# A change to a kernel

A Trainium2 kernel in Tile. Each change is traced through the code before it is run; then its result is given, and at the end why.

## The inputs

From the reference program:

~~~python
D_MODEL = 1024
BATCH = 1
SEQ = 1024
DEPTH = 1
DEC_BATCH = 1
DEC_SEQ = 1024
PAST_LEN = 128
HEAD_DIM = 64
N_HEADS = 8
N_KV = 2
GROUP = N_HEADS // N_KV
ATT_WIDTH = N_HEADS * HEAD_DIM
KV_WIDTH = N_KV * HEAD_DIM
GM_HEADS = 8
GM_HD = 64
GM_WIDTH = GM_HEADS * GM_HD
MIX_WIDTH = ATT_WIDTH + GM_WIDTH
IN_WIDTH = ATT_WIDTH + 2 * KV_WIDTH + 2 * GM_WIDTH
BLK = 128
WINDOW = 128
CHUNK = 128
N_BUCKETS = 32
MAX_DIST = 128
D_FF = int(math.ceil(8 * D_MODEL / 3 / 256) * 256)
EPS = 1e-6
NEG = -1e30
kernel_name = "hymba_style_window_gqa_gmlp_encoder"
_drawn_inputs = setup_inputs
def setup_inputs(seed: int = 0) -> dict:
    key = jax.random.key(seed)
    ks = jax.random.split(key, 20)
    f = jnp.float32
    nrm = lambda k, shape, s: jax.random.normal(k, shape, f) * s
    L = DEPTH
    return {
        "x_prompt": nrm(ks[0], (BATCH, SEQ, D_MODEL), 1.0),
        "x_sample": nrm(ks[1], (DEC_BATCH, DEC_SEQ, D_MODEL), 1.0),
        "rel_bias_table": nrm(ks[2], (N_BUCKETS, N_HEADS), 0.5),
        "norm1": 1.0 + nrm(ks[3], (L, D_MODEL), 0.05),
        "w_in": nrm(ks[4], (L, D_MODEL, IN_WIDTH), D_MODEL ** -0.5),
        "q_gain": 1.0 + nrm(ks[5], (L, HEAD_DIM), 0.05),
        "k_gain": 1.0 + nrm(ks[6], (L, HEAD_DIM), 0.05),
        "sink": nrm(ks[7], (L, N_HEADS), 0.5),
        "v_gain": 1.0 + nrm(ks[8], (L, GM_WIDTH), 0.05),
        "w_s": nrm(ks[9], (L, GM_HEADS, CHUNK, CHUNK), CHUNK ** -0.5),
        "b_s": 1.0 + nrm(ks[10], (L, GM_HEADS, CHUNK), 0.1),
        "attn_out_gain": 1.0 + nrm(ks[11], (L, ATT_WIDTH), 0.05),
        "gmlp_out_gain": 1.0 + nrm(ks[12], (L, GM_WIDTH), 0.05),
        "w_o": nrm(ks[13], (L, MIX_WIDTH, D_MODEL), MIX_WIDTH ** -0.5),
        "norm2": 1.0 + nrm(ks[14], (L, D_MODEL), 0.05),
        "w_gate": nrm(ks[15], (L, D_MODEL, D_FF), D_MODEL ** -0.5),
        "w_up": nrm(ks[16], (L, D_MODEL, D_FF), D_MODEL ** -0.5),
        "w_down": nrm(ks[17], (L, D_FF, D_MODEL), D_FF ** -0.5),
    }
def setup_inputs(seed=0):
    import zlib
    import numpy as np
    out = dict(_drawn_inputs(seed))
    spreads = {}
    factors = {'sink': 64.0, 'v_gain': 3.129, 'b_s': 3.565}
    for name, (base, spread) in spreads.items():
        noise = np.random.default_rng([zlib.crc32(name.encode()), seed]).standard_normal(out[name].shape)
        drawn = base * np.exp(spread * noise) if base else spread * noise
        out[name] = __import__('jax').numpy.asarray(drawn.astype(out[name].dtype))
    for name, factor in factors.items():
        out[name] = (out[name] * factor).astype(out[name].dtype)
    return out
~~~

## The kernel

This version passes the check below.

~~~python
import math
from contextlib import ExitStack
import concourse.bass as bass
import concourse.tile as tile
from concourse import mybir
from concourse.masks import make_identity
from concourse._compat import with_exitstack
F32 = mybir.dt.float32
F32R = mybir.dt.float32r
F16 = mybir.dt.float16
AF = mybir.ActivationFunctionType
ALU = mybir.AluOpType
AX = mybir.AxisListType
P = 128
D = 1024
KD = D // P
NT = 16
TS = 8
NH = 8
NKV = 2
HD = 64
AW = 512
GW = 512
NF = 22
EPS = 1e-6
NEG = -1e30
SQRT_2_PI = math.sqrt(2.0 / math.pi)
GROUP = 4
FG = 2
@with_exitstack
def kernel_body(
    ctx: ExitStack,
    tc: tile.TileContext,
    xn: bass.AP,
    xT: bass.AP,
    w_in: bass.AP,
    w_o: bass.AP,
    wg: bass.AP,
    wu: bass.AP,
    wd: bass.AP,
    wsT: bass.AP,
    bsT: bass.AP,
    g1: bass.AP,
    go: bass.AP,
    n2: bass.AP,
    qg2: bass.AP,
    kg2: bass.AP,
    sink: bass.AP,
    vg: bass.AP,
    tab: bass.AP,
    onehot: bass.AP,
    out: bass.AP,
):
    nc = tc.nc
    cp = ctx.enter_context(tc.tile_pool(name="cp", bufs=1))
    sm = ctx.enter_context(tc.tile_pool(name="sm", bufs=4))
    big = ctx.enter_context(tc.tile_pool(name="big", bufs=4))
    k4p = ctx.enter_context(tc.tile_pool(name="k4p", bufs=1))
    psm = ctx.enter_context(tc.tile_pool(name="psm", bufs=4, space=bass.MemoryType.PSUM))
    psx = ctx.enter_context(tc.tile_pool(name="psx", bufs=4, space=bass.MemoryType.PSUM))
    dr = ctx.enter_context(tc.tile_pool(name="dr", bufs=1, space=bass.MemoryType.DRAM))
    slots = {"L": 10, "M": 8, "XL": 3, "XN": 3, "S": 11}
    def k4(tag, name, shape=(P, D), dt=F32):
        return k4p.tile(list(shape), dt, tag=tag, name=name, bufs=slots[tag])
    def h16(name, shape=(P, KD, 512), dt=F32R):
        return big.tile(list(shape), dt, tag="h16", name=name)
    def small(name, w, bufs=2, dt=F32):
        return sm.tile([P, w], dt, tag=f"s_{name}", name=name, bufs=bufs)
    def mm(name, shape):
        return psm.tile(list(shape), F32, tag="mm", name=name)
    def xx(name, shape):
        return psx.tile(list(shape), F32, tag="xx", name=name)
    def split(hi, lo, src):
        nc.scalar.copy(hi, src)
        nc.vector.tensor_sub(lo, src, hi.bitcast(F32))
    def split_gain(hi, lo, src, gain):
        nc.scalar.mul(hi, src, gain)
        nc.vector.scalar_tensor_tensor(lo, src, gain, hi.bitcast(F32), ALU.mult, ALU.subtract)
    load = nc.sync.dma_start
    store = nc.sync.dma_start
    ident = cp.tile([P, P], F32, name="ident")
    make_identity(nc, ident)
    nhalf = cp.tile([P, 16], F32, name="nhalf")
    nc.gpsimd.memset(nhalf, -0.5)
    phalf = cp.tile([P, 2], F32, name="phalf")
    nc.gpsimd.memset(phalf, 0.5)
    ones = k4("S", "ones", (P, P))
    nc.gpsimd.memset(ones, 1.0)
    def const(name, shape, src):
        t = cp.tile(list(shape), F32, name=name)
        nc.scalar.dma_start(t, src)
        return t
    g1s = const("g1s", [P, KD], g1)
    qgs = const("qgs", [P, 1], qg2)
    kgs = const("kgs", [P, 1], kg2)
    sks = const("sks", [P, NH], sink.to_broadcast([P, NH]))
    gos = const("gos", [P, KD], go)
    bss = const("bss", [P, NH], bsT)
    qg8 = cp.tile([P, 1], F32, name="qg8")
    nc.vector.tensor_scalar_mul(qg8, qgs, 1.0 / math.sqrt(HD))
    def rsqrt_mean(name, ms, w, eps):
        t = small(name + "_e", w)
        nc.vector.tensor_scalar_add(t, ms, eps)
        r = small(name + "_r", w)
        nc.gpsimd.tensor_tensor(r, t, nhalf[:, :w], ALU.pow)
        return r
    mix_a = [dr.tile([P, AW], F32, name=f"mix_a{t}") for t in range(NT)]
    mix_g = [dr.tile([P, GW], F32, name=f"mix_g{t}") for t in range(NT)]
    x1_d = [dr.tile([P, D], F32, name=f"x1_d{t}") for t in range(NT)]
    t_d = [[dr.tile([P, 4, 512], F32, name=f"t_d{s}_{i}") for i in range(7)] for s in range(2)]
    act_d = [dr.tile([P, NF // 2, 2, 512], F32, name=f"act_d{i}") for i in range(7)]
    wt_d = [dr.tile([P, NF // 2, 512], F32, name=f"wt_d{i}") for i in range(2)]
    SKEW = 640
    row_d = dr.tile([NH, P * SKEW + P], F32, name="row_d")
    rstd1 = [cp.tile([P, 1], F32, name=f"rstd1_{t}") for t in range(NT)]
    w_in_v = w_in.rearrange("(k p) c -> p k c", p=P)
    wq_hi = h16("wq_hi")
    wq_lo = h16("wq_lo")
    wkv = h16("wkv", (P, 2, KD, 256))
    hT = {}
    def split_x(t):
        st = k4("XL", f"xs{t}", (P, KD, P))
        load(st, xT[t])
        hi = k4("S", f"xh{t}", (P, KD, P), F32R)
        lo = k4("S", f"xl{t}", (P, KD, P), F32R)
        split(hi, lo, st)
        hT[t] = lambda k, hi=hi, lo=lo: (hi[:, k, :], lo[:, k, :])
    def calc_rstd1(t):
        xt = k4("XN", f"xn{t}")
        load(xt, xn[t])
        ms = small("x_ms", 1)
        nc.scalar.activation(xt, xt, AF.Square, scale=1.0 / 32.0, accum_out=ms)
        e = small("x_e", 1)
        nc.vector.tensor_scalar_add(e, ms, EPS)
        nc.gpsimd.tensor_tensor(rstd1[t], e, nhalf[:, :1], ALU.pow)
    def mm3(ps, x, w_hi, w_lo, first, last):
        xh, xl = x
        nc.tensor.matmul(ps, xh, w_hi, start=first, stop=False)
        nc.tensor.matmul(ps, xh, w_lo, start=False, stop=False)
        nc.tensor.matmul(ps, xl, w_hi, start=False, stop=last)
    def load_wq(k):
        st = k4("XN", f"wq{k}", (P, AW))
        load(st, w_in_v[:, k, 0:AW])
        split_gain(wq_hi[:, k, :], wq_lo[:, k, :], st, g1s[:, k : k + 1])
    def load_wkv(k0):
        st = k4("XN", f"wkv{k0}", (P, 4, 256))
        load(st, w_in_v[:, k0 : k0 + 4, AW : AW + 256])
        for j in range(4):
            k = k0 + j
            split_gain(wkv[:, 0, k, :], wkv[:, 1, k, :], st[:, j, :], g1s[:, k : k + 1])
    pq0 = [mm(f"pq{t}", [P, AW]) for t in range(GROUP)]
    his, los = [], []
    for k in range(KD):
        load_wq(k)
        if k % 2 == 0:
            st = k4("XL", f"xs_s{k}", (P, 2, GROUP, P))
            lo = k4("L", f"xl_s{k}", (P, 2, GROUP, P), F32R)
            hi = k4("M", f"xh_s{k}", (P, 2, GROUP, P), F32R)
            his.append(hi)
            los.append(lo)
        j = k % 2
        load(st[:, j], xT[0:GROUP, :, k, :].rearrange("t p j -> p t j"))
        split(hi[:, j], lo[:, j], st[:, j])
        for t in range(GROUP):
            mm3(pq0[t], (hi[:, j, t, :], lo[:, j, t, :]), wq_hi[:, k, :], wq_lo[:, k, :], k == 0, k == KD - 1)
    for t in range(GROUP):
        hT[t] = lambda k, t=t: (his[k // 2][:, k % 2, t, :], los[k // 2][:, k % 2, t, :])
    for k0 in (0, 4):
        load_wkv(k0)
    tabs = cp.tile([NKV * 16 + 1, NH], F32, name="tabs")
    nc.gpsimd.memset(tabs, NEG)
    nc.scalar.dma_start(tabs[0:32, :], tab)
    oh = k4("S", "oh", (33, 512))
    nc.scalar.dma_start(oh, onehot)
    ps_row = xx("ps_row", [NH, 512])
    nc.tensor.matmul(ps_row, tabs, oh, start=True, stop=True)
    rows = k4("S", "rows", (NH, 512))
    nc.vector.tensor_copy(rows, ps_row)
    store(
        bass.AP(
            tensor=row_d.tensor,
            offset=row_d.offset,
            ap=[[P * SKEW + P, NH], [SKEW + 1, P], [1, 512]],
        ),
        rows[:, None, :].to_broadcast([NH, P, 512]),
    )
    bias = h16("bias", (P, NH, 384), F32)
    load(
        bias,
        bass.AP(
            tensor=row_d.tensor,
            offset=row_d.offset + 127,
            ap=[[SKEW, P], [P * SKEW + P, NH], [1, 384]],
        ),
    )
    junk = k4("S", "junk", (P, KD, P))
    vss = cp.tile([P, 2], F32, name="vss")
    nc.gpsimd.memset(vss, 0.0)
    nc.scalar.activation(junk, wkv[:, 0, :, P:256].bitcast(F32), AF.Square, accum_out=vss[:, 0:1])
    ps_v = xx("ps_v", [P, 2])
    nc.tensor.matmul(ps_v, ones, vss, start=True, stop=True)
    vtot = cp.tile([P, 1], F32, name="vtot")
    nc.vector.tensor_scalar_add(vtot, ps_v[:, 0:1], 1e-37)
    sv = cp.tile([P, 1], F32, name="sv")
    isv = cp.tile([P, 1], F32, name="isv")
    nc.gpsimd.tensor_tensor(sv, vtot, nhalf[:, :1], ALU.pow)
    nc.gpsimd.tensor_tensor(isv, vtot, phalf[:, :1], ALU.pow)
    nc.vector.tensor_scalar_mul(sv, sv, 512.0)
    nc.vector.tensor_scalar_mul(isv, isv, 1.0 / 512.0)
    kT = {}
    vS = {}
    def seq_tiles(s):
        kT[s] = [[k4("L", f"k{c}{s}_{v}", (P, TS * P), F32R) for v in range(NKV)] for c in "hl"]
        vS[s] = k4("L", f"v{s}", (P, TS, 2, P), F16)
    qT = {}
    live = {}
    def proj_pieces(t):
        s, i = divmod(t, TS)
        if t < GROUP:
            pq = pq0[t]
        else:
            pq = mm(f"pq{t}", [P, AW])
            for k in range(KD):
                mm3(pq, hT[t](k), wq_hi[:, k, :], wq_lo[:, k, :], k == 0, k == KD - 1)
                yield
        r1 = rstd1[t]
        qk = k4("S", f"qk{t}")
        live[t] = qk
        nc.scalar.mul(qk[:, 0:AW], pq, r1)
        pkv = mm(f"pkv{t}", [P, 256])
        for k in range(KD):
            mm3(pkv, hT[t](k), wkv[:, 0, k, :], wkv[:, 1, k, :], k == 0, k == KD - 1)
            if k % 2:
                yield
        nc.scalar.mul(qk[:, AW : AW + P], pkv[:, 0:P], r1)
        rs = small("rs", 1)
        nc.vector.tensor_mul(rs, r1, sv)
        nc.scalar.mul(vS[s][:, i, 0, :], pkv[:, P:256], rs)
        nc.vector.scalar_tensor_tensor(
            vS[s][:, i, 1, :], pkv[:, P:256], rs, vS[s][:, i, 0, :], ALU.mult, ALU.subtract
        )
        yield
    def qk_norm(t):
        qk = live[t]
        sq = k4("XN", f"sq{t}")
        nc.scalar.activation(sq[:, 0:640], qk[:, 0:640], AF.Square, scale=0.125)
        ss = small("qk_ss", 10)
        nc.vector.tensor_reduce(ss, sq[:, 0:640].rearrange("p (h d) -> p h d", d=HD), AX.X, ALU.add)
        live[t] = (qk, rsqrt_mean("qk", ss, 10, EPS))
    def qk_scale(t):
        qk, rqk = live[t]
        kd = qk[:, 640:896].rearrange("p (v c d) -> p v c d", v=NKV, c=2)
        nc.vector.tensor_tensor(
            kd,
            qk[:, AW : AW + P].rearrange("p (v d) -> p v d", v=NKV)[:, :, None, :].to_broadcast([P, NKV, 2, HD]),
            rqk[:, 8:10][:, :, None, None].to_broadcast([P, NKV, 2, HD]),
            ALU.mult,
        )
        qd = qk[:, 0:AW].rearrange("p (h d) -> p h d", h=NH)
        nc.vector.tensor_tensor(qd, qd, rqk[:, 0:8][:, :, None].to_broadcast([P, NH, HD]), ALU.mult)
    def qk_transpose(t):
        s, i = divmod(t, TS)
        qk = live.pop(t)[0]
        pk = mm(f"pk{t}", [P, NKV, P])
        for v in range(NKV):
            nc.tensor.transpose(pk[:, v, :], qk[:, 640 + v * P : 640 + (v + 1) * P], ident)
        for v in range(NKV):
            split_gain(
                kT[s][0][v][:, i * P : (i + 1) * P],
                kT[s][1][v][:, i * P : (i + 1) * P],
                pk[:, v, :],
                kgs,
            )
        qt = k4("S", f"qt{t}", (P, NH, P), F32R)
        pt = mm(f"pt{t}", [P, NH // 2, P])
        for j in range(NH // 2):
            nc.tensor.transpose(pt[:, j, :], qk[:, j * P : (j + 1) * P], ident)
        pairs = qt.rearrange("p (a b) t -> p a b t", b=2)
        for b in range(2):
            rows, other = slice(b * HD, b * HD + HD), slice((1 - b) * HD, (2 - b) * HD)
            nc.scalar.mul(pairs[rows, :, b, :], pt[rows], qg8[rows])
            nc.vector.scalar_tensor_tensor(
                pairs[other, :, b, :], pt[rows], qg8[rows], pairs[rows, :, b, :].bitcast(F32), ALU.mult, ALU.subtract
            )
        qT[t] = qt
    class Attn:
        def __init__(self, t):
            self.t = t
            self.s, self.i = divmod(t, TS)
            self.lo_b, hi_b = max(self.i - 1, 0), min(self.i + 1, TS - 1)
            self.nb = hi_b - self.lo_b + 1
            self.W = self.nb * P
            self.off = (self.lo_b - self.i + 1) * P
            self.mx = small("mx", NH)
            self.sums = small("sums", NH)
            self.prs = {}
            self.pTs = {}
        def scores(self, h):
            t, W = self.t, self.W
            hp, j = divmod(h, 2)
            if j == 0:
                self.prs[hp] = k4("M", f"sc{t}_{hp}", (P, 2, 384))
            sc = self.prs[hp]
            v = h // 4
            ps = xx(f"ps{t}_{h}", [P, 384])
            keys = slice(self.lo_b * P, self.lo_b * P + W)
            nc.tensor.matmul(ps[:, :W], qT[t][:, h, :], kT[self.s][0][v][:, keys], start=True, stop=False)
            nc.tensor.matmul(ps[:, :W], qT[t][:, h, :], kT[self.s][1][v][:, keys], start=False, stop=True)
            nc.vector.tensor_tensor_reduce(
                out=sc[:, j, :W],
                in0=ps[:, :W],
                in1=bias[:, h, self.off : self.off + W],
                scale=1.0,
                scalar=NEG,
                op0=ALU.add,
                op1=ALU.max,
                accum_out=self.mx[:, h : h + 1],
            )
            if j == 1:
                nm = small("nm", 2)
                nc.vector.tensor_scalar_mul(nm, self.mx[:, h - 1 : h + 1], -1.0)
                for j in range(2):
                    nc.scalar.activation(
                        sc[:, j, :W],
                        sc[:, j, :W],
                        AF.Exp,
                        bias=nm[:, j : j + 1],
                        accum_out=self.sums[:, h - 1 + j : h + j],
                    )
        def norm(self):
            ab = small("ab", 16)
            m = small("m", NH)
            nc.vector.tensor_max(m, self.mx, sks)
            nc.vector.tensor_sub(ab[:, 0:8], self.mx, m)
            nc.vector.tensor_sub(ab[:, 8:16], sks, m)
            nc.scalar.activation(ab, ab, AF.Exp)
            self.ab = ab
        def norm2(self):
            ab = self.ab
            den = small("den", NH)
            nc.vector.tensor_mul(den, self.sums, ab[:, 0:8])
            nc.vector.tensor_add(den, den, ab[:, 8:16])
            nc.vector.reciprocal(den, den)
            self.f = small("f", NH)
            nc.vector.scalar_tensor_tensor(self.f, ab[:, 0:8], isv, den, ALU.mult, ALU.mult)
        def turn(self, h):
            t, W = self.t, self.W
            if h % 2 == 0:
                self.pT = k4("M", f"pT{t}_{h}", (P, 2, 2, 384), F16)
            sc = self.prs[h // 2]
            pt = xx(f"ptr{t}_{h}", [P, 384])
            for b in range(self.nb):
                nc.tensor.transpose(pt[:, b * P : (b + 1) * P], sc[:, h % 2, b * P : (b + 1) * P], ident)
            pT = self.pT[:, h % 2]
            nc.scalar.copy(pT[:, 0, :W], pt[:, :W])
            nc.vector.tensor_sub(pT[:, 1, :W], pt[:, :W], pT[:, 0, :W])
            self.pTs[h] = pT
        def pv(self, h):
            if h == 0:
                self.po = mm(f"po{self.t}", [P, NH, HD])
            pT = self.pTs.pop(h)
            v = h // 4
            for b in range(self.nb):
                vh = vS[self.s][:, self.lo_b + b, 0, v * HD : (v + 1) * HD]
                vl = vS[self.s][:, self.lo_b + b, 1, v * HD : (v + 1) * HD]
                bs = slice(b * P, (b + 1) * P)
                nc.tensor.matmul(self.po[:, h, :], pT[:, 0, bs], vh, start=b == 0, stop=False)
                nc.tensor.matmul(self.po[:, h, :], pT[:, 0, bs], vl, start=False, stop=False)
                nc.tensor.matmul(self.po[:, h, :], pT[:, 1, bs], vh, start=False, stop=b == self.nb - 1)
        def finish(self):
            t = self.t
            o = k4("S", f"o{t}", (P, 2, AW))
            nc.vector.tensor_tensor(
                o[:, 0].rearrange("p (h d) -> p h d", h=NH),
                self.po,
                self.f[:, :, None].to_broadcast([P, NH, HD]),
                ALU.mult,
            )
            ms = small("a_ms", 1)
            nc.scalar.activation(o[:, 1], o[:, 0], AF.Square, scale=1.0 / math.sqrt(AW), accum_out=ms)
            self.o, self.ra = o, rsqrt_mean("a", ms, 1, EPS)
        def finish2(self):
            o = self.o
            nc.vector.tensor_scalar_mul(o[:, 0], o[:, 0], self.ra)
            store(mix_a[self.t], o[:, 0])
    wgl = {}
    def load_gw(nm_, c0):
        hi = h16(f"w{nm_}_hi")
        lo = h16(f"w{nm_}_lo")
        wgl[nm_] = (hi, lo)
        for k0 in range(0, KD, 2):
            st = k4("XL", f"st{nm_}{k0}", (P, 2, 512))
            load(st, w_in_v[:, k0 : k0 + 2, c0 : c0 + 512])
            for j in range(2):
                k = k0 + j
                split_gain(hi[:, k, :], lo[:, k, :], st[:, j, :], g1s[:, k : k + 1])
    pxg = {}
    def gm_pieces(t, z):
        nm_ = ("gv", "gu")[z]
        if z == 0:
            pxg[t] = k4("S", f"xg{t}", (P, 2, GW))
        ps = mm(f"p{nm_}{t}", [P, GW])
        for k in range(KD):
            mm3(ps, hT[t](k), wgl[nm_][0][:, k, :], wgl[nm_][1][:, k, :], k == 0, k == KD - 1)
            yield
        nc.scalar.mul(pxg[t][:, z], ps, rstd1[t])
        yield
    def run(it, n=None):
        while n is None or n > 0:
            if next(it, "end") == "end":
                return False
            if n is not None:
                n -= 1
        return True
    seq_tiles(0)
    for t in range(GROUP):
        calc_rstd1(t)
    for t in range(GROUP):
        run(proj_pieces(t))
        qk_norm(t)
        if t >= 1:
            qk_scale(t - 1)
            qk_transpose(t - 1)
    split_x(GROUP)
    calc_rstd1(GROUP)
    prev = done = None
    for n in range(NT + 1):
        if n + 4 == TS:
            seq_tiles(1)
        nxt = n + 3
        filler = iter(())
        if n == NT - 3:
            load_gw("gv", 1280)
        if GROUP <= nxt < NT:
            filler = proj_pieces(nxt)
        elif n in (NT - 2, NT - 1):
            filler = gm_pieces(n - (NT - 2), 0)
        cur = Attn(n) if n < NT else None
        for h in range(NH):
            if prev is not None:
                prev.turn(h)
            if cur is not None:
                cur.scores(h)
            run(filler, 2)
            if prev is not None and h > 0:
                prev.pv(h - 1)
            if h == 1:
                if prev is not None:
                    prev.norm2()
                if GROUP - 1 <= nxt - 1 < NT:
                    qk_scale(nxt - 1)
            if h == 2 and done is not None:
                done.finish2()
            if h == 3 and GROUP - 1 <= nxt - 1 < NT:
                qk_transpose(nxt - 1)
            if h == 4 and n >= 1:
                if nxt + 1 < NT:
                    split_x(nxt + 1)
                    calc_rstd1(nxt + 1)
                elif nxt + 1 < NT + 2:
                    split_x(nxt + 1 - NT)
        run(filler)
        if GROUP <= nxt < NT:
            qk_norm(nxt)
        if cur is not None:
            cur.norm()
        if prev is not None:
            prev.pv(NH - 1)
            prev.finish()
        if cur is not None:
            qT.pop(n - 1, None)
        prev, done = cur, prev
    done.finish2()
    load_gw("gu", 768)
    ws_hi = k4("L", "ws_hi", (P, NH, P), F32R)
    ws_lo = k4("L", "ws_lo", (P, NH, P), F32R)
    st = k4("XL", "ws_st", (P, NH, P))
    load(st, wsT)
    split(ws_hi, ws_lo, st)
    vgs = k4("XN", "vgs", (P, GW))
    nc.scalar.dma_start(vgs, vg.to_broadcast([P, GW]))
    grp = {}
    def gm_chain(t):
        gi, c = divmod(t, GROUP)
        if c == 0:
            grp[gi] = (
                [k4("L", f"u{gi}_{c}", (P, 2, GW)) for c in range(2)],
                [k4("L", f"vh{gi}_{c}", (P, 4, GROUP, HD), F32R) for c in range(2)],
                [k4("L", f"vl{gi}_{c}", (P, 4, GROUP, HD), F32R) for c in range(2)],
            )
        us, vh, vl = grp[gi]
        xg = pxg.pop(t)
        tt = k4("S", f"tt{t}", (P, 2, GW))
        nc.scalar.activation(tt, xg, AF.Square)
        nc.vector.tensor_scalar(tt, tt, 0.044715 * SQRT_2_PI, SQRT_2_PI, ALU.mult, ALU.add)
        nc.vector.tensor_mul(tt, tt, xg)
        nc.scalar.activation(tt, tt, AF.Tanh)
        u2 = us[c // 2][:, c % 2, :]
        nc.vector.scalar_tensor_tensor(xg[:, 0], tt[:, 0], 1.0, xg[:, 0], ALU.add, ALU.mult)
        nc.vector.scalar_tensor_tensor(u2, tt[:, 1], 1.0, xg[:, 1], ALU.add, ALU.mult)
        ms = small("v_ms", 1)
        nc.scalar.activation(tt[:, 0], xg[:, 0], AF.Square, scale=1.0 / math.sqrt(GW), accum_out=ms)
        rv = rsqrt_mean("v", ms, 1, 4.0 * EPS)
        nc.vector.scalar_tensor_tensor(xg[:, 0], xg[:, 0], rv, vgs, ALU.mult, ALU.mult)
        for z in range(2):
            src = xg[:, 0, z * 256 : (z + 1) * 256].rearrange("p (h d) -> p h d", h=4)
            split(vh[z][:, :, c, :], vl[z][:, :, c, :], src)
    def gm_group(gi):
        us, vh, vl = grp[gi]
        for h in range(NH):
            ps = xx(f"sg{gi}_{h}", [P, GROUP, HD])
            z, j = divmod(h, 4)
            vhh, vll = vh[z][:, j], vl[z][:, j]
            nc.tensor.matmul(ps, ws_hi[:, h, :], vhh, start=True, stop=False)
            nc.tensor.matmul(ps, ws_hi[:, h, :], vll, start=False, stop=False)
            nc.tensor.matmul(ps, ws_lo[:, h, :], vhh, start=False, stop=True)
            for c2 in range(2):
                u2 = us[c2][:, :, h * HD : (h + 1) * HD]
                nc.vector.scalar_tensor_tensor(
                    u2, ps[:, c2 * 2 : c2 * 2 + 2, :], bss[:, h : h + 1], u2, ALU.add, ALU.mult
                )
        for c in range(GROUP):
            t = gi * GROUP + c
            g = us[c // 2][:, c % 2, :]
            jk = k4("S", f"gj{t}", (P, GW))
            ms = small("g_ms", 1)
            nc.scalar.activation(jk, g, AF.Square, scale=1.0 / math.sqrt(GW), accum_out=ms)
            rg = rsqrt_mean("g", ms, 1, 4.0 * EPS)
            nc.vector.tensor_scalar_mul(jk, g, rg)
            store(mix_g[t], jk)
    wo_hi, wo_lo = [], []
    def load_wo(k):
        tag = "M" if k < 4 else "L"
        lo = k4(tag, f"wol{k}", (P, D), F32R)
        st = k4("XN", f"wos{k}")
        load(st, w_o[k * P : (k + 1) * P, :])
        hi = k4(tag, f"woh{k}", (P, D), F32R)
        split_gain(hi, lo, st, gos[:, k : k + 1])
        wo_hi.append(hi)
        wo_lo.append(lo)
    for t in range(NT):
        if t + 1 < NT and t >= 1:
            split_x(t + 1)
        if t >= 2:
            run(gm_pieces(t, 0))
        if t >= 4 and t % GROUP == 0:
            gm_group(t // GROUP - 1)
        run(gm_pieces(t, 1))
        if 8 <= t < 12:
            load_wo(t - 8)
        gm_chain(t)
    n2b = k4("S", "n2b")
    nc.scalar.dma_start(n2b, n2.to_broadcast([P, D]))
    h2 = {}
    st_b = {}
    def o_turn(t):
        mx_ = k4("XL", f"mix{t}")
        load(mx_[:, 0:AW], mix_a[t])
        load(mx_[:, AW:D], mix_g[t])
        xt = k4("XN", f"xr{t}")
        load(xt, xn[t])
        mh = k4("S", f"mh{t}", (P, KD, P), F32R)
        ml = k4("S", f"ml{t}", (P, KD, P), F32R)
        for z in range(2):
            pt = xx(f"pm{t}_{z}", [P, 4, P])
            for j in range(4):
                k = z * 4 + j
                nc.tensor.transpose(pt[:, j, :], mx_[:, k * P : (k + 1) * P], ident)
            split(mh[:, z * 4 : z * 4 + 4, :], ml[:, z * 4 : z * 4 + 4, :], pt)
        st_b[t] = (xt, mh, ml)
    def o_proj(t):
        xt, mh, ml = st_b[t]
        pss = [mm(f"pw{t}_{z}", [P, 512]) for z in range(2)]
        for k0 in (0, 4):
            for z in range(2):
                sl = slice(z * 512, (z + 1) * 512)
                for k in range(k0, k0 + 4):
                    mm3(pss[z], (mh[:, k, :], ml[:, k, :]), wo_hi[k][:, sl], wo_lo[k][:, sl], k == 0, k == KD - 1)
        for z in range(2):
            sl = slice(z * 512, (z + 1) * 512)
            nc.vector.tensor_add(xt[:, sl], pss[z], xt[:, sl])
        store(x1_d[t], xt)
        xs = k4("S", f"xs{t}")
        ms = small("x1_ms", 1)
        nc.scalar.activation(xs, xt, AF.Square, scale=1.0 / 32.0, accum_out=ms)
        r2 = rsqrt_mean("x1", ms, 1, EPS)
        nc.vector.scalar_tensor_tensor(xs, xt, r2, n2b, ALU.mult, ALU.mult)
        st_b[t] = xs
    hfs = {}
    def o_h2(t):
        s, i = divmod(t, TS)
        half, q = divmod(i, 4)
        xs = st_b.pop(t)
        hf = k4("S", f"hf{t}", (P, KD, P))
        for z in range(2):
            pt = xx(f"ph{t}_{z}", [P, 4, P])
            for j in range(4):
                k = z * 4 + j
                nc.tensor.transpose(pt[:, j, :], xs[:, k * P : (k + 1) * P], ident)
            nc.scalar.copy(hf[:, z * 4 : z * 4 + 4, :], pt)
        cs = slice(q * P, (q + 1) * P)
        if half == 0:
            hfs[t] = hf
            store(t_d[s][B11][:, :, cs], hf[:, 0:4, :])
            store(t_d[s][B21][:, :, cs], hf[:, 4:8, :])
            return
        h0 = hfs.pop(t - 4)
        b11, b21, b12, b22 = h0[:, 0:4, :], h0[:, 4:8, :], hf[:, 0:4, :], hf[:, 4:8, :]
        store(t_d[s][B22][:, :, cs], b22)
        ta = k4("L", f"ta{t}", (P, 2, 4, P))
        tb = k4("L", f"tb{t}", (P, 2, 4, P))
        nc.vector.tensor_sub(ta[:, 0], b12, b11)
        nc.vector.tensor_sub(ta[:, 1], b22, ta[:, 0])
        nc.vector.tensor_sub(tb[:, 0], b22, b12)
        nc.vector.tensor_sub(tb[:, 1], b21, ta[:, 1])
        for op, src in ((T1, ta[:, 0]), (T2, ta[:, 1]), (T3, tb[:, 0]), (T4, tb[:, 1])):
            store(t_d[s][op][:, :, cs], src)
    B11, T2, B21, T3, T1, T4, B22 = range(7)
    tops = [None] * 7
    def load_top(s, i):
        if i < 4:
            tile_ = h16(f"top{s}_{i}", (P, 2, 4, 512))
            parts = [(tile_[:, 0, 2 * z : 2 * z + 2, :], tile_[:, 1, 2 * z : 2 * z + 2, :]) for z in range(2)]
        else:
            parts = []
            for z in range(2):
                tag = "XN" if i == 6 and z == 1 else "L"
                parts.append(tuple(k4(tag, f"top{s}_{i}_{z}{c}", (P, 2, 512), F32R) for c in "hl"))
        for z in range(2):
            st = k4("XL", f"tst{s}_{i}_{z}", (P, 2, 512))
            load(st, t_d[s][i][:, 2 * z : 2 * z + 2, :])
            split(parts[z][0], parts[z][1], st)
        tops[i] = lambda k: (parts[k // 2][0][:, k % 2, :], parts[k // 2][1][:, k % 2, :])
    o_turn(0)
    gm_group(NT // GROUP - 1)
    for k in range(4, 8):
        load_wo(k)
    order = [s * TS + q + 4 * h for s in range(2) for q in range(4) for h in range(2)]
    o_turn(order[1])
    for n, t in enumerate(order):
        o_proj(t)
        if n + 2 < NT:
            o_turn(order[n + 2])
        if n >= 1:
            o_h2(order[n - 1])
        if 9 <= n < 13:
            load_top(0, n - 9)
    o_h2(order[-1])
    for i in range(4, 7):
        load_top(0, i)
    raws, wops, ssum = {}, {}, {}
    mats = [(s, p, m) for s in range(2) for p in range(NF // 2) for m in range(2)]
    def load_raw(key):
        s, p, m = key
        w = (wg, wu)[m]
        raws[key] = []
        for c in range(2):
            r = k4("XL", f"raw{s}_{p}_{m}_{c}", (P, KD, P))
            load(r, w[2 * p + c])
            raws[key].append(r)
    def prep_op(key, i):
        nm = "_".join(map(str, key))
        r0, r1 = raws[key]
        a11, a12, a21, a22 = r0[:, 0:4, :], r0[:, 4:8, :], r1[:, 0:4, :], r1[:, 4:8, :]
        if i == 1:
            ssum[key] = k4("S", f"ss{nm}", (P, 2, 4, P))
            nc.vector.tensor_add(ssum[key][:, 0], a21, a22)
            nc.vector.tensor_sub(ssum[key][:, 1], ssum[key][:, 0], a11)
        elif i == 3:
            s3 = k4("S", f"st{nm}", (P, 2, 4, P))
            nc.vector.tensor_sub(s3[:, 0], a11, a21)
            nc.vector.tensor_sub(s3[:, 1], a12, ssum[key][:, 1])
            ssum[key, 1] = s3
        src = (
            a11,
            i == 1 and ssum[key][:, 1],
            a12,
            i == 3 and ssum[key, 1][:, 0],
            i == 4 and ssum[key][:, 0],
            a22,
            i == 6 and ssum[key, 1][:, 1],
        )[i]
        op = k4("M", f"op{nm}_{i}", (P, 2, 4, P), F32R)
        split(op[:, 0], op[:, 1], src)
        wops[key, i] = op
    def product(key, i, ps, first, last):
        op = wops.pop((key, i))
        for k in range(4):
            th, tl = tops[i](k)
            more = dict(skip_group_check=not first)
            nc.tensor.matmul(ps, op[:, 0, k, :], th, start=first and k == 0, stop=False, **more)
            nc.tensor.matmul(ps, op[:, 0, k, :], tl, start=False, stop=False, **more)
            nc.tensor.matmul(ps, op[:, 1, k, :], th, start=False, stop=last and k == 3, **more)
    gates = {}
    def matrix(key, nxt):
        s, p, m = key
        nm = "_".join(map(str, key))
        bank = (mm, xx)[m]
        if m == 0:
            gates[s, p] = [k4("S", f"g{s}_{p}_{c}", (P, 2, 512)) for c in range(2)]
        g0, g1 = gates[s, p]
        ua = k4("S", f"ua{nm}", (P, 2, 512))
        ub = k4("S", f"ub{nm}", (P, 2, 512))
        u2, p7, p5 = ua[:, 0], ub[:, 0], ub[:, 1]
        def prep(i):
            if nxt is not None:
                prep_op(nxt, i)
        def gate(dst, src):
            nc.scalar.activation(dst, src, AF.Silu)
        def up(g, src):
            nc.vector.tensor_mul(g, src, g)
        out_ = gate if m == 0 else up
        pa = bank(f"pa{nm}", [P, 512])
        product(key, 0, pa, True, True)
        nc.scalar.copy(u2, pa)
        prep(0)
        pb = bank(f"pb{nm}", [P, 512])
        product(key, 1, pb, True, True)
        prep(1)
        nc.vector.tensor_add(u2, pb, u2)
        product(key, 2, pa, False, True)
        out_(g0[:, 0], pa)
        prep(2)
        pc = bank(f"pc{nm}", [P, 512])
        product(key, 3, pc, True, True)
        nc.scalar.copy(p7, pc)
        prep(3)
        pd = bank(f"pd{nm}", [P, 512])
        product(key, 4, pd, True, True)
        nc.scalar.copy(p5, pd)
        prep(4)
        nc.vector.tensor_add(p7, p7, u2)
        product(key, 5, pc, False, True)
        c21, c12, c22 = (g1[:, 0], g0[:, 1], g1[:, 1]) if m == 0 else (ua[:, 1], u2, p7)
        nc.vector.tensor_add(c21, pc, u2)
        out_(g1[:, 0], c21)
        prep(5)
        product(key, 6, pd, False, True)
        nc.vector.tensor_add(c22, p7, p5)
        out_(g1[:, 1], c22)
        prep(6)
        nc.vector.tensor_add(c12, pd, u2)
        out_(g0[:, 1], c12)
        if m == 1:
            del gates[s, p]
            sa = k4("S", f"sa{s}_{p}", (P, 2, 512))
            sb = k4("S", f"sb{s}_{p}", (P, 2, 512))
            nc.vector.tensor_add(sa[:, 0], g0[:, 1], g1[:, 1])
            nc.vector.tensor_sub(sa[:, 1], sa[:, 0], g0[:, 0])
            nc.vector.tensor_sub(sb[:, 0], g0[:, 0], g0[:, 1])
            nc.vector.tensor_sub(sb[:, 1], g1[:, 0], sa[:, 1])
            acts = (g0[:, 0], sa[:, 1], g1[:, 0], sb[:, 0], sa[:, 0], g1[:, 1], sb[:, 1])
            for i, a in enumerate(acts):
                store(act_d[i][:, p, s, :], a)
    load_raw(mats[0])
    for i in range(7):
        prep_op(mats[0], i)
    for n, key in enumerate(mats):
        nxt = mats[n + 1] if n + 1 < len(mats) else None
        if nxt is not None:
            load_raw(nxt)
        matrix(key, nxt)
        if n == len(mats) // 2 - 1:
            for i in range(7):
                load_top(1, i)
    wsrc = {}
    def wd_block(p, j, z):
        c = 2 * p + j
        return wd[c * P : (c + 1) * P, z * 512 : (z + 1) * 512]
    def down_prep(i, p):
        st = k4("XL", f"as{i}_{p}", (P, 2, 512))
        load(st, act_d[i][:, p])
        ah = k4("S", f"ah{i}_{p}", (P, 2, 512), F32R)
        al = k4("S", f"al{i}_{p}", (P, 2, 512), F32R)
        wa = k4("XN", f"wa{i}_{p}", (P, 2, 512))
        w, x = wa[:, 0], wa[:, 1]
        if i == 0:
            load(w, wd_block(p, 0, 0))
        elif i == 2:
            load(w, wd_block(p, 1, 0))
        elif i == 6:
            load(w, wd_block(p, 1, 1))
        elif i == 1:
            wb = k4("L", f"wb{i}_{p}", (P, 512))
            load(x, wd_block(p, 0, 1))
            load(wb, wd_block(p, 0, 0))
            load(w, wd_block(p, 1, 1))
            nc.vector.tensor_sub(x, x, wb)
            store(wt_d[0][:, p, :], x)
            nc.vector.tensor_sub(w, w, x)
            store(wt_d[1][:, p, :], w)
        elif i == 3:
            load(w, wd_block(p, 1, 1))
            load(x, wd_block(p, 0, 1))
            nc.vector.tensor_sub(w, w, x)
        elif i == 4:
            load(w, wt_d[0][:, p, :])
        elif i == 5:
            load(w, wd_block(p, 1, 0))
            load(x, wt_d[1][:, p, :])
            nc.vector.tensor_sub(w, w, x)
        wop = k4("M", f"wop{i}_{p}", (P, 2, 512), F32R)
        split(wop[:, 0], wop[:, 1], w)
        split(ah, al, st)
        return ah, al, wop
    def down_mm(banks, ops, first, last, more):
        ah, al, wop = ops
        for b in range(8):
            s, q = divmod(b, 4)
            cs = slice(q * P, (q + 1) * P)
            ps = banks[b]
            kw = dict(skip_group_check=more)
            nc.tensor.matmul(ps, ah[:, s, cs], wop[:, 0], start=first, stop=False, **kw)
            nc.tensor.matmul(ps, ah[:, s, cs], wop[:, 1], start=False, stop=False, **kw)
            nc.tensor.matmul(ps, al[:, s, cs], wop[:, 0], start=False, stop=last, **kw)
    def x1_block(b, h, z, nm):
        s, q = divmod(b, 4)
        t = s * TS + h * 4 + q
        y = k4("L", f"y{nm}_{b}", (P, 512))
        sl = slice(z * 512, (z + 1) * 512)
        load(y, x1_d[t][:, sl])
        return y, out[t][:, sl]
    ub = h16("ub", (P, 8, 512), F32)
    vb = h16("vb", (P, 8, 512), F32)
    plan = [0, 2, 1, 3, 5, 4, 6]
    steps = [(i, p) for i in plan for p in range(NF // 2)]
    ready = down_prep(*steps[0])
    banks = None
    for n, (i, p) in enumerate(steps):
        ops = ready
        if n + 1 < len(steps):
            ready = down_prep(*steps[n + 1])
        more = i in (2, 5, 6)
        if p == 0 and not more:
            banks = [(mm, xx)[b // 4](f"pd{i}_{b}", [P, 512]) for b in range(8)]
        down_mm(banks, ops, p == 0 and not more, p == NF // 2 - 1, more)
        if p < NF // 2 - 1:
            continue
        for b in range(8):
            u, v, ps = ub[:, b], vb[:, b], banks[b]
            if i == 0:
                nc.scalar.copy(u, ps)
            elif i == 1:
                nc.vector.tensor_add(u, ps, u)
            elif i == 3:
                nc.vector.tensor_add(v, ps, u)
            else:
                h, z = {2: (0, 0), 5: (1, 0), 4: (1, 1), 6: (0, 1)}[i]
                y, dst = x1_block(b, h, z, i)
                if i in (5, 6):
                    nc.vector.tensor_add(y, y, u)
                elif i == 4:
                    nc.vector.tensor_add(y, y, v)
                nc.vector.tensor_add(y, ps, y)
                store(dst, y)
_OUT_SHAPE = (NT, P, D)
def _bucket_onehot():
    import numpy as np
    rel = np.arange(512) - 255
    half, exact, md = 16, 8, 128
    ret = (rel > 0).astype(np.int32) * half
    n = np.abs(rel)
    large = exact + (
        np.log(np.maximum(n, 1).astype(np.float32) / exact) / np.log(md / exact) * (half - exact)
    ).astype(np.int32)
    large = np.minimum(large, half - 1)
    b = ret + np.where(n < exact, n, large)
    oh = np.zeros((33, 512), np.float32)
    band = n <= 128
    oh[b[band], np.nonzero(band)[0]] = 1.0
    oh[32, ~band] = 1.0
    return oh
def _layout(inputs):
    import numpy as np
    a = {k: np.asarray(v) for k, v in inputs.items()}
    x = np.concatenate([a["x_prompt"], a["x_sample"]], axis=1).reshape(NT, P, D)
    xT = x.reshape(NT, P, KD, P).transpose(0, 3, 2, 1)
    def cols(w):
        return w[0].reshape(KD, P, NF, P).transpose(2, 1, 0, 3)
    def per_part(v):
        return v.reshape(-1, P).T
    arrays = [
        ("xn", x),
        ("xT", xT),
        ("w_in", a["w_in"][0]),
        ("w_o", a["w_o"][0]),
        ("wg", cols(a["w_gate"])),
        ("wu", cols(a["w_up"])),
        ("wd", a["w_down"][0]),
        ("wsT", a["w_s"][0].transpose(2, 0, 1)),
        ("bsT", a["b_s"][0].T),
        ("g1", per_part(a["norm1"])),
        ("go", per_part(np.concatenate([a["attn_out_gain"], a["gmlp_out_gain"]], axis=1))),
        ("n2", a["norm2"].reshape(1, D)),
        ("qg2", np.concatenate([a["q_gain"]] * 2, axis=1).reshape(P, 1)),
        ("kg2", np.concatenate([a["k_gain"]] * 2, axis=1).reshape(P, 1)),
        ("sink", a["sink"].reshape(1, NH)),
        ("vg", a["v_gain"].reshape(1, GW)),
        ("tab", a["rel_bias_table"]),
        ("onehot", _bucket_onehot()),
    ]
    return [(n, np.ascontiguousarray(v)) for n, v in arrays]
def kernel(**inputs):
    import concourse.bacc as _bacc
    import concourse.tile as _tile
    from concourse import mybir as _mybir
    from concourse.bass_utils import run_bass_kernel_spmd as _run
    nc = _bacc.Bacc("TRN2", target_bir_lowering=False, num_devices=1)
    arrays, args = {}, []
    for name, a in _layout(inputs):
        arrays[f"in_{name}_dram"] = a
        args.append(
            nc.dram_tensor(f"in_{name}_dram", a.shape, _mybir.dt.from_np(a.dtype), kind="ExternalInput").ap()
        )
    args.append(nc.dram_tensor("out_0_dram", _OUT_SHAPE, F32, kind="ExternalOutput").ap())
    with _tile.TileContext(nc) as tc:
        kernel_body(tc, *args)
    r = _run(nc, [arrays], core_ids=[0])
    y = r.results[0]["out_0_dram"].reshape(2, 1, TS * P, D)
    return y[0], y[1]
~~~

## The check

Each version is built for the chip and then run in the instruction-level simulator with its race detector on. The run must end, and the outputs must be finite and agree with the reference within bounds. A version can fail by a data race, a semaphore race, a deadlock, NaN or inf, wrong values, a read of memory that it has not written, or a refusal by the build. The simulator fills memory that was never written with NaN and refuses most reads of bytes that still belong to an earlier tile. Tile gives a tile its slot at its first write; tiles of one tag take their slots in the order in which the code first writes them, while other ready work may be reordered; a deadlock over slots is found when the kernel is built.

## Change 1, to the kernel above

~~~diff
--- before.py
+++ after.py
@@ -59,7 +59,7 @@
     psm = ctx.enter_context(tc.tile_pool(name="psm", bufs=4, space=bass.MemoryType.PSUM))
     psx = ctx.enter_context(tc.tile_pool(name="psx", bufs=4, space=bass.MemoryType.PSUM))
     dr = ctx.enter_context(tc.tile_pool(name="dr", bufs=1, space=bass.MemoryType.DRAM))
-    slots = {"L": 10, "M": 8, "XL": 3, "XN": 3, "S": 11}
+    slots = {"L": 12, "M": 8, "XL": 3, "XN": 3, "S": 9}
     def k4(tag, name, shape=(P, D), dt=F32):
         return k4p.tile(list(shape), dt, tag=tag, name=name, bufs=slots[tag])
     def h16(name, shape=(P, KD, 512), dt=F32R):
@@ -109,7 +109,6 @@
     x1_d = [dr.tile([P, D], F32, name=f"x1_d{t}") for t in range(NT)]
     t_d = [[dr.tile([P, 4, 512], F32, name=f"t_d{s}_{i}") for i in range(7)] for s in range(2)]
     act_d = [dr.tile([P, NF // 2, 2, 512], F32, name=f"act_d{i}") for i in range(7)]
-    wt_d = [dr.tile([P, NF // 2, 512], F32, name=f"wt_d{i}") for i in range(2)]
     SKEW = 640
     row_d = dr.tile([NH, P * SKEW + P], F32, name="row_d")
     rstd1 = [cp.tile([P, 1], F32, name=f"rstd1_{t}") for t in range(NT)]
@@ -369,7 +368,7 @@
                 nc.tensor.matmul(self.po[:, h, :], pT[:, 1, bs], vh, start=False, stop=b == self.nb - 1)
         def finish(self):
             t = self.t
-            o = k4("S", f"o{t}", (P, 2, AW))
+            o = k4("L", f"o{t}", (P, 2, AW))
             nc.vector.tensor_tensor(
                 o[:, 0].rearrange("p (h d) -> p h d", h=NH),
                 self.po,
@@ -591,7 +590,7 @@
         s, i = divmod(t, TS)
         half, q = divmod(i, 4)
         xs = st_b.pop(t)
-        hf = k4("S", f"hf{t}", (P, KD, P))
+        hf = k4("L", f"hf{t}", (P, KD, P))
         for z in range(2):
             pt = xx(f"ph{t}_{z}", [P, 4, P])
             for j in range(4):
@@ -624,10 +623,9 @@
         else:
             parts = []
             for z in range(2):
-                tag = "XN" if i == 6 and z == 1 else "L"
-                parts.append(tuple(k4(tag, f"top{s}_{i}_{z}{c}", (P, 2, 512), F32R) for c in "hl"))
+                parts.append(tuple(k4("L", f"top{s}_{i}_{z}{c}", (P, 2, 512), F32R) for c in "hl"))
         for z in range(2):
-            st = k4("XL", f"tst{s}_{i}_{z}", (P, 2, 512))
+            st = k4("XN", f"tst{s}_{i}_{z}", (P, 2, 512))
             load(st, t_d[s][i][:, 2 * z : 2 * z + 2, :])
             split(parts[z][0], parts[z][1], st)
         tops[i] = lambda k: (parts[k // 2][0][:, k % 2, :], parts[k // 2][1][:, k % 2, :])
@@ -637,17 +635,6 @@
         load_wo(k)
     order = [s * TS + q + 4 * h for s in range(2) for q in range(4) for h in range(2)]
     o_turn(order[1])
-    for n, t in enumerate(order):
-        o_proj(t)
-        if n + 2 < NT:
-            o_turn(order[n + 2])
-        if n >= 1:
-            o_h2(order[n - 1])
-        if 9 <= n < 13:
-            load_top(0, n - 9)
-    o_h2(order[-1])
-    for i in range(4, 7):
-        load_top(0, i)
     raws, wops, ssum = {}, {}, {}
     mats = [(s, p, m) for s in range(2) for p in range(NF // 2) for m in range(2)]
     def load_raw(key):
@@ -752,9 +739,22 @@
             acts = (g0[:, 0], sa[:, 1], g1[:, 0], sb[:, 0], sa[:, 0], g1[:, 1], sb[:, 1])
             for i, a in enumerate(acts):
                 store(act_d[i][:, p, s, :], a)
-    load_raw(mats[0])
+    for n, t in enumerate(order):
+        if n == NT - 1:
+            load_raw(mats[0])
+        o_proj(t)
+        if n + 2 < NT:
+            o_turn(order[n + 2])
+        if n >= 1:
+            o_h2(order[n - 1])
+        if 9 <= n < 13:
+            load_top(0, n - 9)
     for i in range(7):
         prep_op(mats[0], i)
+        if i in (4, 5):
+            load_top(0, i)
+    o_h2(order[-1])
+    load_top(0, 6)
     for n, key in enumerate(mats):
         nxt = mats[n + 1] if n + 1 < len(mats) else None
         if nxt is not None:
@@ -763,42 +763,39 @@
         if n == len(mats) // 2 - 1:
             for i in range(7):
                 load_top(1, i)
-    wsrc = {}
-    def wd_block(p, j, z):
-        c = 2 * p + j
-        return wd[c * P : (c + 1) * P, z * 512 : (z + 1) * 512]
+    wds = []
+    def load_wd(p):
+        if p < 4:
+            if p % 2 == 0:
+                wds.append(h16(f"wd{p}", (P, 2, 2, 2, 512), F32))
+                wds.append(wds[-1])
+            blk = wds[p][:, p % 2]
+            parts = [blk[:, 0], blk[:, 1]]
+        else:
+            parts = [k4("L" if p < 10 else "M", f"wd{p}_{j}", (P, 2, 512)) for j in range(2)]
+        for j in range(2):
+            c = 2 * p + j
+            load(parts[j], wd[c * P : (c + 1) * P, :].rearrange("p (z d) -> p z d", z=2))
+        wblk[p] = parts
+    wblk = {}
     def down_prep(i, p):
         st = k4("XL", f"as{i}_{p}", (P, 2, 512))
         load(st, act_d[i][:, p])
+        if i == 0:
+            load_wd(p)
+        x1, x2 = wblk[p][0][:, 0], wblk[p][0][:, 1]
+        x3, x4 = wblk[p][1][:, 0], wblk[p][1][:, 1]
         ah = k4("S", f"ah{i}_{p}", (P, 2, 512), F32R)
         al = k4("S", f"al{i}_{p}", (P, 2, 512), F32R)
-        wa = k4("XN", f"wa{i}_{p}", (P, 2, 512))
-        w, x = wa[:, 0], wa[:, 1]
-        if i == 0:
-            load(w, wd_block(p, 0, 0))
-        elif i == 2:
-            load(w, wd_block(p, 1, 0))
-        elif i == 6:
-            load(w, wd_block(p, 1, 1))
-        elif i == 1:
-            wb = k4("L", f"wb{i}_{p}", (P, 512))
-            load(x, wd_block(p, 0, 1))
-            load(wb, wd_block(p, 0, 0))
-            load(w, wd_block(p, 1, 1))
-            nc.vector.tensor_sub(x, x, wb)
-            store(wt_d[0][:, p, :], x)
-            nc.vector.tensor_sub(w, w, x)
-            store(wt_d[1][:, p, :], w)
+        w = {0: x1, 2: x3, 3: x2, 5: x3, 4: x1, 6: x4}.get(i)
+        if i == 1:
+            wt = k4("M", f"wt{p}", (P, 512))
+            w = wt
+            nc.vector.tensor_sub(x1, x2, x1)
+            nc.vector.tensor_sub(w, x4, x1)
+            nc.vector.tensor_sub(x3, x3, w)
         elif i == 3:
-            load(w, wd_block(p, 1, 1))
-            load(x, wd_block(p, 0, 1))
-            nc.vector.tensor_sub(w, w, x)
-        elif i == 4:
-            load(w, wt_d[0][:, p, :])
-        elif i == 5:
-            load(w, wd_block(p, 1, 0))
-            load(x, wt_d[1][:, p, :])
-            nc.vector.tensor_sub(w, w, x)
+            nc.vector.tensor_sub(w, x4, x2)
         wop = k4("M", f"wop{i}_{p}", (P, 2, 512), F32R)
         split(wop[:, 0], wop[:, 1], w)
         split(ah, al, st)
@@ -816,7 +813,7 @@
     def x1_block(b, h, z, nm):
         s, q = divmod(b, 4)
         t = s * TS + h * 4 + q
-        y = k4("L", f"y{nm}_{b}", (P, 512))
+        y = k4("XN", f"y{nm}_{b}", (P, 512))
         sl = slice(z * 512, (z + 1) * 512)
         load(y, x1_d[t][:, sl])
         return y, out[t][:, sl]
~~~

### Trace

1. The hunks, in order.
- `slots`: L 10→12, S 11→9; the sum of 4 KiB slots stays 35.
- `wt_d` DRAM tiles removed.
- `finish`: `o` moves from S to L.
- `o_h2`: `hf` moves from S to L.
- `load_top`: all parts of tops 4..6 in L; staging `tst` from XL to XN.
- The `o_proj` loop moves below `matrix`; `load_raw(mats[0])` enters at n = 15; `load_top(0, 4)` and `(0, 5)` go inside the `prep_op` loop, before `o_h2(order[-1])`.
- `load_wd` keeps `wd` resident: p<4 in two h16 tiles, p 4..9 in L, p = 10 in M.
- `down_prep` updates those blocks in place; new M tile `wt`.
- `x1_block`: `y` from L to XN.

2. Space. `wd{p}` of shape (P,2,2,2,512) fp32 is 16 KiB, the h16 size. `wd{p}_{j}` is 4 KiB, `wt` 2 KiB. No tag's slot grows in size and the k4p total is unchanged.

3. Attention, tag L (12). Each `seq_tiles` holds 4 kT tiles and 1 vS tile. Both sequences make 10. The four `xl_s` tiles are last read by `proj_pieces(3)`, before the loop. `o{n-1}` is written in `finish` and stored by `done.finish2()` at h == 2 of the next trip, so at most two are live. 10 + 2 = 12 fits.

4. Attention, tag S (9). At trip n, h == 4, when `split_x(n+4)` writes: qT[n] (scores h 5..7 still to come), qT[n+1], qT[n+2], xh/xl(n+3) (filler has run 10 of 13 yields), qk(n+3) (written after the 8th yield), and xh/xl(n+4). qk(n+2) was read out at h == 3. That is 8.
At n = 14, 15: xh/xl 0 and 1, xg0, xg1 and two qT give at most 8.
gMLP: xh/xl(t), xh/xl(t+1), xg, and tt or gj give 6 to 7. L there holds 2 ws tiles plus 6 group tiles; group gi is consumed by `gm_group` at t = 4(gi+1) before `gm_chain` writes the next group.

5. `o_proj` loop, tag L. `load_wo(4..7)` holds 8 tiles until `o_proj(15)`. Before that: ws 2 + group 3's 6 = 8, all last read in `gm_group(3)`, which precedes `load_wo(4)`. With `order` = 0,4,1,5,…,11,15, `o_h2(0)` writes hf0; `o_h2(4)` writes hf4, ta, tb. 8 + 4 = 12, exactly the count. hf1 then waits only on reads already issued.
Tag S: n2b, mh/ml of two tiles, two xs, and one more pair gives at most 9 with releases behind it.

6. Tail, tag L. After n = 15, hf11 is live until `o_h2(15)`; the wo tiles are released. `load_top(0, 4)` and `(0, 5)` take 8, giving 9. `o_h2(15)` takes hf15, ta, tb: 12. `load_top(0, 6)` takes 4 after hf11, hf15, ta, tb are read by the stores. Tops 4..6 then hold all 12, and nothing in `matrix` uses L.

7. Are the moved `load_top(0, 4)`, `(0, 5)` reads written? They read `t_d[0][T1]` and `t_d[0][T4]`. `store(t_d[s][op][:, :, cs], src)` for s = 0 finishes in `o_h2(7)` at n = 8. `o_h2(15)` writes only s = 1. Tile orders store before load on these pool tiles.

8. Moved `load_raw(mats[0])`. XL (3): the last `o_turn` is at n = 13; `tst` left XL. raw0 and raw1 take 2 and are read by `prep_op` 0..5. `load_raw(mats[1])` needs 2 more, with the earlier pair already read. M (8): wo k<4 are released by `o_proj(15)`, written before the 7 ops. XN (3): xr tiles and `tst`, each read straight after its load.

9. `matrix`, tag S (9). End of m = 0: g0, g1, ua, ub, ss, st for next: 6 (ss and st of the current key were read during the previous matrix). In m = 1: g0, g1, ua, ub, ss, st, sa, sb: 8. n2b and xs15 end before. It fits.

10. Down phase slots. h16 (4): wd0, wd2, ub, vb; `bias`, wq, wgu and tops 0..3 are dead by the last `matrix`. L: p 4..9 × 2 = 12, first written after the tops' last reads; `y` left L, so nothing else asks for it. M: wd10_0, wd10_1, two wop, wt: 5. XN: `y` is loaded, added, stored in turn. `wds` indexing: p = 0 appends entries 0, 1; p = 2 appends 2, 3; `wds[p][:, p % 2]` is valid for p 0..3.

11. Values. x1 = (j0, z0), x2 = (j0, z1), x3 = (j1, z0), x4 = (j1, z1), matching `wd_block(p, j, z)`. `plan` = 0, 2, 1, 3, 5, 4, 6.
- i = 0 splits x1, i = 2 splits x3, both unmodified. For p = 10, i = 2 is prepared before i = 1.
- i = 1: `tensor_sub(x1, x2, x1)` gives x2−x1, the old `wt_d[0]`. w = x4−(x2−x1), the old `wt_d[1]`. x3 becomes x3−w.
- i = 3: w is x2; `tensor_sub(w, x4, x2)` gives x4−x2; x2's last other use was i = 1.
- i = 5 splits x3−w, i = 4 splits x2−x1, i = 6 splits x4. All equal the old operands.
Could the overwrite of x1 and x3 pass the earlier `split` reads? These are pool tiles, and Tile tracks write-after-read on them; the matmuls read `wop`, not the blocks.

12. Legality. The subtractions are fp32 SBUF, full overlap where they are in place, all starting at partition 0. The rearranged `wd` load has a contiguous last dimension of 512. `wblk` is defined before the first `down_prep` call; `B11` and friends before the moved loop.

13. Queue order. Loads and stores share the sync queue; every load that waits for a slot waits on reads written earlier in the code, as steps 5, 6 and 10 count. At `load_top(1, i)`, tops of s = 0 are last read in matrix 21, and `tst` in XN no longer competes with raw tiles. Removing `wt_d` drops only its own store-to-load waits.

14. Weighing. No unwritten read, no value change and no overfilled tag was found. The riskiest places are tag L at exactly 12 in `o_h2` and the tail, closed by the release of the wo tiles in `o_proj`, of `ta`, `tb` by their stores and of `hf` by the `tensor_sub` lines of `o_h2`. The in-place updates close on the order of `plan`. The remaining risk is a slot deadlock at build from a tight count. The forecast is a pass.

Verdict before the run: it passes the check (chance of passing: 80 in 100).

### Result

The version passed the check.

## Why change 1 passed

A near version deadlocked:

~~~text
DeadlockException: Deadlock detected!
Tile y2_3_15388 (needed by I-15389, InstDMACopy from kernel.py::818) is waiting for a slot of tag 'XN' of pool 'k4p' (bufs=3); all of that tag's slots are held by y2_0_15376, y2_1_15380, y2_2_15384.
Tile wd10_0_14933 (needed by I-14935, InstDMACopy from kernel.py::778) is waiting for a slot of tag 'L' of pool 'k4p' (bufs=12); all of that tag's slots are held by wd4_0_14711, wd4_1_14712, wd5_0_14748, wd5_1_14749, wd6_0_14785, wd6_1_14786, wd7_0_14822, wd7_1_14823, wd8_0_14859, wd8_1_14860, wd9_0_14896, wd9_1_14897.
[cut]
~~~

From that version to this one:

~~~diff
--- before.py
+++ after.py
@@ -773,5 +773,5 @@
             parts = [blk[:, 0], blk[:, 1]]
         else:
-            parts = [k4("L", f"wd{p}_{j}", (P, 2, 512)) for j in range(2)]
+            parts = [k4("L" if p < 10 else "M", f"wd{p}_{j}", (P, 2, 512)) for j in range(2)]
         for j in range(2):
             c = 2 * p + j
~~~

The tightest place is tag L in the down phase. `load_wd` runs only at `i == 0`, and the blocks stay live until `i` = 4 (`wd{p}_0`, which holds x1) or `i` = 6 (`wd{p}_1`, which holds x4), the last two passes of `plan`. Blocks p 0..3 sit in two h16 tiles. The seven blocks p 4..10 need two tiles each, 14 in all, and L has 12 slots. The line `k4("L" if p < 10 else "M", f"wd{p}_{j}", (P, 2, 512))` keeps L at 6 × 2 = 12 and sends `wd10_0` and `wd10_1` to M (8), beside `wop` and `wt`.

The rule comes from the code and the message: a tag cannot hold more live tiles than its `bufs`, and a slot returns only after the tile's last use, read or write. The near version put all 14 in L. Its message shows `wd10_0` waiting while `wd4_0` to `wd9_1` hold all 12. Their last reads come in later steps of `plan`, which follow the `i == 0`, p = 10 step that needs `wd10_0`. The wait of `y2_3` on XN is likely downstream: the three `y2` tiles are read by adds on `ps`, which needs that stalled accumulation. The same `y` line passes here. The deadlock was found at build, so no program existed. A chip run of this version: not run.

The trace in hindsight. Step 10 decided it: "p 4..9 × 2 = 12" in L, `wd10` in M. Step 11 checked the in-place operands correctly.

Step 7 stands: `o_h2(order[n - 1])` at n = 8 handles tile `order[7]` = 7. Step 8 is false in "each read straight after its load": an `xr` tile is loaded in `o_turn(order[n + 2])` and first read in `o_proj` two trips later, so two `xr` tiles are live and `tst` takes the third XN slot. Step 6 is false in saying that `hf11` is released by stores: its last reads are the `tensor_sub` lines of `o_h2(15)`, which still precede `load_top(0, 6)`.

Step 14 named `o_h2` and the tail as the riskiest places and left out the down-phase count, also exactly 12, which the near version broke. Step 5's S count, "at most 9", was loosely derived. The result settles the doubt about a slot deadlock at build.

To carry over. When a change keeps blocks resident across a whole multi-pass loop, count the tiles each tag holds until their last pass and compare with its `bufs`, including the last loop index.
